# A change to a kernel

A Trainium2 kernel in raw Bass. Each change is traced through the code before it is run; then its result is given, and at the end why.

## The inputs

From the reference program:

~~~python
D_MODEL = 1024
BATCH = 1
SEQ = 512
DEPTH = 1
SSD_EXPAND = 2
D_INNER = SSD_EXPAND * D_MODEL
SSD_HEAD_DIM = 64
SSD_HEADS = D_INNER // SSD_HEAD_DIM
SSD_GROUPS = 8
SSD_STATE = 128
SSD_CONV = 5
SSD_CHUNK = 128
CONV_DIM = D_INNER + 2 * SSD_GROUPS * SSD_STATE
ATTN_HEAD_DIM = 64
ATTN_Q_HEADS = D_MODEL // ATTN_HEAD_DIM
ATTN_KV_HEADS = 4
ATTN_WIDTH = ATTN_Q_HEADS * ATTN_HEAD_DIM
KV_WIDTH = ATTN_KV_HEADS * ATTN_HEAD_DIM
WINDOW = 128
BLOCK = 128
N_BUCKETS = 32
MAX_DISTANCE = 128
D_FF = 4 * D_MODEL
EPS = 1e-6
IN_SPLITS = (D_INNER, CONV_DIM, 2 * SSD_HEADS, ATTN_WIDTH, KV_WIDTH, KV_WIDTH, 2 * D_MODEL)
N_IN = sum(IN_SPLITS)
DEPTH_2 = 2
N_A_LAYERS = DEPTH_2 // 2
N_B_LAYERS = DEPTH_2 - N_A_LAYERS
CHUNK = 128
A_WIDTH = 2 * D_MODEL
A_GROUPS = 8
A_GROUP_CH = A_WIDTH // A_GROUPS
HEAD_DIM = 64
N_Q_HEADS = D_MODEL // HEAD_DIM
N_KV_HEADS = 4
Q_PER_KV = N_Q_HEADS // N_KV_HEADS
B_WIDTH = N_Q_HEADS * HEAD_DIM
KV_WIDTH_2 = N_KV_HEADS * HEAD_DIM
def setup_inputs(seed=0):
    out = dict(first_inputs(seed))
    for name, value in second_inputs(seed + 1).items():
        if name != "x":
            out[name + "_2"] = value
    return out
def setup_inputs(seed=0):
    import zlib
    import numpy as np
    out = dict(_drawn_inputs(seed))
    spreads = {}
    factors = {'attn_sink': 8.0, 'a_ln_g_2': 3.626, 'a_ln_b_2': 8.0}
    for name, (base, spread) in spreads.items():
        noise = np.random.default_rng([zlib.crc32(name.encode()), seed]).standard_normal(out[name].shape)
        drawn = base * np.exp(spread * noise) if base else spread * noise
        out[name] = __import__('jax').numpy.asarray(drawn.astype(out[name].dtype))
    for name, factor in factors.items():
        out[name] = (out[name] * factor).astype(out[name].dtype)
    return out
~~~

## The kernel

This version passes the check below. Parts that the changes do not touch are left out, as marked.

~~~python
from contextlib import ExitStack
import math
import numpy as np
import concourse.bass as bass
from concourse import mybir
F32 = mybir.dt.float32
FR = mybir.dt.float32r
ALU = mybir.AluOpType
ACT = mybir.ActivationFunctionType
AX = mybir.AxisListType
P = 128
TOK = 512
NT = TOK // P
DM = 1024
KT = DM // P
NCOL = 512
DI = 2048
G = 8
R = 4
HP = 64
GW = R * HP
NH = G * R
NQ = 16
# ... lines 24 to 36 stand in the diff
                  ("conv_w", 160), ("conv_b", 32), ("d_skip", 32), ("a_log", 64), ("dt_bias", 64),
                  ("sink1", 16), ("sink2", 16), ("b_s", 8), ("b_gate", 16)):
    PC[_name] = _n
    _n += _w
# ... lines 41 to 45 left out
        self.eng, self.sem, self.n, self.i, self.n0, self.per = eng, sem, 0, None, 0, 0
# ... lines 47 to 62 left out
def two_blocks(nc, d, out):
    ctx = ExitStack()
    with ctx:
        map_start = (nc.sbuf_base + 31) // 32 * 32
        def at(name, offset, shape, dt=F32):
            return nc.alloc_sbuf_tensor_at(name, shape, dt, offset=map_start + offset)
        def sem(name):
            return ctx.enter_context(nc.semaphore(name))
        KB = 1024
        A0, B0, W0, RAW0, X0, R0, C0 = 0, 32 * KB, 96 * KB, 128 * KB, 144 * KB, 160 * KB, 198 * KB
        a_hi = at("a_hi", A0, [P, KT, TOK], FR)
        a_lo = at("a_lo", A0 + 16 * KB, [P, KT, TOK], FR)
# ... lines 75 to 87 left out
        small = at("small", c_at + 4 * KB + 512, [P, 80])
# ... lines 89 to 93 left out
        def col(name, i, n=1):
            return par[:, PC[name] + i:PC[name] + i + n]
# ... lines 96 to 170 left out
        vv = at("vv", B0 + 32 * KB, [P, NT, DI])
        y_hi = [[at(f"y_hi{j}_{k}", o + k * w, [P, TOK], FR) for k in range(4)]
                for j, (o, w) in enumerate(((B0 + 24 * KB, 2 * KB), (R0 + 16 * KB, 2 * KB), (B0 + 34 * KB, 8 * KB)))]
        y_lo = [[at(f"y_lo{j}_{k}", o + k * w, [P, TOK], FR) for k in range(4)]
# ... lines 175 to 182 stand in the diff
        ln_b = at("ln_b", R0 + 24 * KB, [P, DI])
        wsT = at("wsT", R0 + 32 * KB, [P, G, P])
        junk2 = at("junk2", B0 + 24 * KB, [P, DI])
        ws_cur = at("ws_cur", R0 + 36 * KB, [P, 2, P])
        class Spare:
            def __init__(self, name, hi, lo):
                self.tiles_hi = [at(f"{name}_hi{k}", o, [P, NCOL], FR) for k, o in enumerate(hi)]
                self.tiles_lo = [at(f"{name}_lo{k}", o, [P, NCOL], FR) for k, o in enumerate(lo)]
            def hi(self, k):
                return self.tiles_hi[k][:, :]
            def lo(self, k):
# ... lines 194 to 199 left out
        mb = [ctx.enter_context(nc.psum_tensor(f"main{m}", [P, 512], F32)) for m in range(4)]
# ... lines 201 to 203 left out
        raw_landed = [sem(f"raw_landed{q}") for q in range(4)]
        hi_done = sem("hi_done")
        lo_done = sem("lo_done")
        step_done = sem("step_done")
        bank_full = sem("bank_full")
        bank_free = sem("bank_free")
        def one_up(count):
            return count + 1
        def load_quarter(eng, p, q, skipped=0):
            if isinstance(p, int):
                src = d["w_stream"][p - skipped, q]
            else:
                src = d["w_stream"][bass.ds(p - skipped, 1), q].rearrange("o p n -> p (o n)")
            eng.dma_start(raw[:, 2 * q:2 * q + 2, :].rearrange("p k n -> p (k n)"), src) \
               .then_inc(raw_landed[q], 16)
        def make_hi(eng, p, k, first=False):
# ... lines 220 to 224 left out
        def make_lo(eng, p, k):
            eng.wait_ge(hi_done, p * 8 + k + 1)
            eng.tensor_tensor(w_lo[:, k, :], raw[:, k, :], w_hi[:, k, :].bitcast(F32),
                              ALU.subtract).then_inc(lo_done, 1)
# ... lines 229 to 242 left out
        def main_step(eng, p, k, act_hi, act_lo, feature_major, og, first=True, last=True, free_wait=True,
                      before=None, after=None):
# ... lines 245 to 264 left out
        def part_step(eng, p, k, act_hi, act_lo, feature_major, og, part, first=True, last=True, spare=None):
# ... lines 266 to 287 left out
        def wait_full(eng, p, og, m):
            if m < 3:
                eng.wait_ge(bank_full, og * 3 + m + 1)
            else:
                eng.wait_ge(step_done, p * 8 + 8)
        slot_landed = [sem(f"slot_landed{m}") for m in range(NT)]
# ... lines 294 to 336 left out
            def at(self, i):
                return i % KT, slice(i // KT * 2 * P, i // KT * 2 * P + 2 * P)
# ... lines 339 to 363 left out
        class RowNorm:
# ... lines 365 to 392 left out
            def root(self, m):
                return small[:, self.s + m:self.s + m + 1]
# ... lines 395 to 404 left out
        minus_half = small[:, 0:1]
# ... lines 406 to 551 left out
        class Attention:
# ... lines 553 to 557 left out
            def span(self, c):
                lo = max(c - 1, 0)
                hi = min(c + (1 if self.w == 384 else 0), NT - 1)
                return lo, hi - lo + 1, (lo - (c - 1)) * P
            def act_take_kv(self, eng, p, og):
                for m in range(4):
                    wait_full(eng, p, og, m)
                    dst = kt_sb[:, m, :] if m < 2 else vt_sb[:, m - 2, :]
# ... lines 566 to 597 left out
            def dve_take_q(self, eng, j, ms):
                for m in ms:
                    for half in range(2):
                        rows, other = slice(half * HP, half * HP + HP), slice(HP - half * HP, 2 * HP - half * HP)
                        eng.wait_ge(q_hi, j * 8 + (self.b * 8 + 2 * m + half + 1))
                        lo = eng.scalar_tensor_tensor(self.q_hl[half][other, m, :], mb[m][rows, :], self.q_scale(j, half * 4 + m),
                                                      self.q_hl[half][rows, m, :].bitcast(F32), ALU.mult, ALU.subtract)
                    lo.then_inc(bank_free, 1)
            def pe_logits(self, eng, j, t, c, og):
# ... lines 607 to 624 left out
                lo, nb, off = self.span(c)
# ... lines 626 to 632 left out
            def pe_turn_p(self, eng, j, t, c):
                n = j * 32 + (self.b * 32 + t * 4 + c)
                lo, nb, off = self.span(c)
# ... lines 636 to 642 left out
            def pe_values(self, eng, j, t, c):
                half = t // 4
                n = j * 32 + (self.b * 32 + t * 4 + c)
                lo, nb, off = self.span(c)
# ... lines 647 to 658 left out
            def dve_logits(self, eng, j, t, cs=range(NT)):
                for c in cs:
                    n = j * 32 + (self.b * 32 + t * 4 + c)
                    lo, nb, off = self.span(c)
# ... lines 663 to 668 left out
                    bias, scale = (bias8[:, t], -1.0) if self.w == 384 else (dist, self.slope(j, t))
# ... lines 670 to 682 left out
            def act_exp(self, eng, j, t, cs):
# ... lines 684 to 689 left out
                for c in cs:
                    lo, nb, off = self.span(c)
# ... lines 692 to 715 left out
            def act_turned(self, eng, j, t, cs=range(NT)):
                for c in cs:
                    n = j * 32 + (self.b * 32 + t * 4 + c)
                    lo, nb, off = self.span(c)
# ... lines 720 to 782 left out
        norm2 = RowNorm(2, None, junk, 12)
# ... lines 784 to 910 left out
            def add(m):
                if m < 3:
                    res.dve_wait_gain(dve, m)
                res.dve_add_one(dve, m)
                res.wait_new(dve, m)
# ... lines 916 to 964 left out
        ln_landed, ws_landed, ws_masked = sem("ln_landed"), sem("ws_landed"), sem("ws_masked")
        v_mean, v_sq, v_ms, v_rs, v_norm = sem("v_mean"), sem("v_sq"), sem("v_ms"), sem("v_rs"), sem("v_norm")
        sp_full, sp_y = sem("sp_full"), sem("sp_y")
        yt_turned, yt_hi, yt_ready = sem("yt_turned"), sem("yt_hi"), sem("yt_ready")
# ... lines 969 to 971 left out
        def ao(k):
# ... lines 973 to 985 left out
        def x_landing(c):
            return 16 * (c + 2 + (c > 2))
        pair_sum = sem("pair_sum")
        pair_full = sem("pair_full")
        taken = [sem(f"taken{j}") for j in range(7)]
        g_sum, g_hi, g_ready = sem("g_sum"), sem("g_hi"), sem("g_ready")
        v_fn, uz_fn = sem("v_fn"), sem("uz_fn")
        f_sum, set_hi, set_ready = sem("f_sum"), sem("set_hi"), sem("set_ready")
        x_kept = sem("x_kept")
        FROM_A, FROM_C, FROM_B, FROM_D = 0, 4, 8, 12
        PAIR_SRC = (FROM_A, FROM_C, FROM_A, FROM_D, FROM_B, FROM_A, FROM_C)
        SUM3, SUM2, SUM4, SUM1 = 0, 2, 4, 6
# ... lines 998 to 1004 stand in the diff
            return raw_x[:, i:i + n, :] if i < 8 else raw[:, i - 8:i - 8 + n, :]
        def pair_hi(eng, c, t):
            base, j, kk = 8 * P_PAIR[c], t // 4, t % 4
            if kk % 2 == 0:
                if PAIR_SUM[j] is None:
                    if PAIR_SRC[j] < 8:
                        eng.wait_ge(slot_landed[PAIR_SRC[j] // 2 + kk // 2], x_landing(c))
                    else:
# ... lines 1013 to 1019 stand in the diff
            eng.wait_ge(hi_done, base + t + 1)
            eng.tensor_tensor(w_lo[:, t % 8, :], pair_tile(t // 4, t % 4)[:, 0, :], w_hi[:, t % 8, :].bitcast(F32),
                              ALU.subtract).then_inc(lo_done, 5 if t == 27 else 1)
        block = ctx.enter_context(nc.Block())
        @block.sync
        def _(sp):
            for m in range(NT):
                sp.wait_ge(slot_landed[m], 16)
            for q in range(4):
                load_quarter(sp, 0, q)
            for semaphore in (logits, biased, values, exp_done, den_done, p_in, att_out, f_ready, sp_y, yt_turned, yt_ready, z_gate, sp_full):
                sp.sem_inc(semaphore, 1)
            with sp.Fori(1, P_IN[2] + 1) as p:
                for q in range(4):
                    sp.wait_ge(lo_done, (p - 1) * 8 + 2 * q + 2)
                    load_quarter(sp, p, q)
            def load_pair(c, i):
                to = raw_x[:, 2 * i:2 * i + 2, :] if i < 4 else raw[:, 2 * i - 8:2 * i - 6, :]
                sp.dma_start(to.rearrange("p k n -> p (k n)"), d["w_pairs"][c, i]).then_inc(slot_landed[i] if i < 4 else side_landed[i % 2], 16)
            def load_x(m):
                sp.dma_start(x_res[:, m, :], x_dram[m]).then_inc(slot_landed[m], 16)
            sp.wait_ge(op1.turned, 2 * KT)
            sp.wait_ge(norm_sq, 2 * NT)
            for m in range(NT):
                res1.wait_new(sp, m)
                sp.dma_start(x_dram[m], x_res[:, m, :]).then_inc(x_kept, 16)
            sp.wait_ge(x_kept, 16 * NT)
# ... lines 1047 to 1059 stand in the diff
                def next_raw(q):
# ... lines 1061 to 1071 stand in the diff
                for i in range(2):
                    sp.wait_ge(lo_done, base + 22 + 2 * i)
                    x_slot(c, i)
                    next_raw(2 + i)
                for i in range(2, 4):
                    sp.wait_ge(lo_done, base + 22 + 2 * i)
                    x_slot(c, i)
                if c < 2:
# ... lines 1080 to 1085 stand in the diff
                            sp.wait_ge(lo_done, (p - 1) * 8 + 2 * q + 2)
                            load_quarter(sp, p, q, 12)
                    sp.wait_ge(op2.turned, 2 * KT)
                    sp.wait_ge(norm_sq, 3 * NT)
                    for m in range(NT):
                        res2.wait_new(sp, m)
                        sp.dma_start(x_dram[m], x_res[:, m, :]).then_inc(x_kept, 16)
                    sp.wait_ge(x_kept, 32 * NT)
                    for i in range(4):
                        load_pair(3, i)
# ... lines 1096 to 1102 stand in the diff
            sp.wait_ge(stored, 16 * NT)
        @block.gpsimd
        def _(pool):
            pool.memset(minus_half, -0.5).then_inc(half_set, 1)
# ... lines 1107 to 1119 left out
            def ssd_pool(gp, half):
# ... lines 1121 to 1127 left out
                pool.tensor_tensor(y_group(g).rearrange("p c (r q) -> p c r q", r=R), x_tok[:, :, :].rearrange("p c (r q) -> p c r q", r=R),
                                   skip[:, :, :].unsqueeze(3).broadcast_to((P, NT, R, HP)), ALU.mult).then_inc(skip_done, 1)
# ... lines 1130 to 1154 left out
            pool.tensor_tensor(f, f, minus_half.broadcast_to((P, (G - NORMED) * NT)), ALU.pow).then_inc(y_rs, 1)
# ... lines 1156 to 1161 left out
            for c in range(3):
# ... lines 1163 to 1165 left out
                for t in range(28):
                    pair_lo(pool, c, t)
            with pool.Fori(P_IN[7], P_V) as p:
                for k in range(KT):
                    make_lo(pool, p, k)
# ... lines 1171 to 1183 stand in the diff
            pool_turn(pool, res3, norm3, P_KV2, spare3)
            with pool.Fori(P_KV2 + 1, NPAN) as p:
                for k in range(KT):
                    make_lo(pool, p, k)
# ... lines 1188 to 1190 left out
        def _(act):
            ch = Chain(act, act_chain)
            def hi(p, ks=range(KT), first=False):
                for k in ks:
                    make_hi(act, p, k, first)
            def load(dst, src, signal):
                act.dma_start(dst, src).then_inc(signal, 16)
# ... lines 1198 to 1204 left out
            norm0.act(act, lambda e, m: e.wait_ge(slot_landed[m], 16))
# ... lines 1206 to 1236 left out
            def centre(g, taken, pair):
                two = TILES[2 * pair:2 * pair + 2]
                act.wait_ge(bank_free, taken + (max(two) + 1))
                for m in two:
                    act.activation(u_acc[:, m, :], u_raw[:, m, :], ACT.Identity, bias=par[:, bass.ds(g * 4 + (PC["conv_b"] + m), 1)],
                                   scale=par[:, bass.ds(g * 20 + (PC["conv_w"] + m * 5 + 2), 1)]).then_inc(centred, 1)
# ... lines 1243 to 1302 left out
            def ssd_act(gp, half):
# ... lines 1304 to 1326 left out
                taken = gp * 12 + (4, 12)[half]
# ... lines 1328 to 1510 left out
            norm2.act_wait_root(act, 2)
# ... lines 1512 to 1515 left out
            left, right = slice(0, 2 * P), slice(2 * P, 4 * P)
            def split_g(count, dst, src):
                act.wait_ge(g_sum, count)
                act.activation(dst, src, ACT.Copy).then_inc(g_hi, 1)
            def pair_his(c, t0, t1):
                for t in range(t0, t1):
                    pair_hi(act, c, t)
            def wait_product(c, j, q):
                if q == 0:
                    act.wait_ge(pair_full, 7 * c + j + 1)
                else:
                    act.wait_ge(step_done, 8 * P_PAIR[c] + 4 * j + 4)
            pair_his(3, 0, 1)
            split_g(4, gs[2][0][:, :, :], g_odd[:, :, right])
            split_g(5, gs[1][0][:, :, :], g_even[:, :, left])
            pair_his(3, 1, 3)
            split_g(6, gs[4][0][:, :, :], g_odd[:, :, left])
            pair_his(3, 3, 7)
# ... lines 1534 to 1541 stand in the diff
                    m = 2 * half + q
                    v = vv[:, m, n * NCOL:(n + 1) * NCOL]
                    act.activation(v, v, ACT.Gelu_apprx_tanh, scale=norm2.root(m),
                                   accum_out=small[:, 64 + n * 4 + m:65 + n * 4 + m]).then_inc(v_fn, 1)
# ... lines 1546 to 1561 stand in the diff
                               accum_out=small[:, 60 + m:61 + m]).then_inc(v_sq, 1)
# ... lines 1563 to 1572 stand in the diff
                for q in range(2):
                    m = 2 * half + q
                    act.activation(dst[:, m, :], dst[:, m, :], func, scale=norm2.root(m)).then_inc(uz_fn, 1)
# ... lines 1576 to 1628 stand in the diff
            for k in range(7):
                hi(P_A2O + 1, [k])
                for t in TURN_AT.get(k, ()):
                    y_round(3, t)
# ... lines 1633 to 1671 left out
        def _(pe):
            def panel(p, og, operand, feature_major, ready=None, first=True, last=True, free_wait=True, aux=None, k_off=0):
                for k in range(KT):
                    if ready is not None:
                        pe.wait_ge(*ready(k))
                    h, l = operand(k + k_off)
                    main_step(pe, p, k, h, l, feature_major, og, first, last, free_wait)
                    if aux is not None:
                        aux(k)
# ... lines 1681 to 1721 left out
            for k in range(KT):
                pe.wait_ge(op0.ready, k + 1)
                both, first = wdt[:, k, :, :].rearrange("p a h -> p (a h)"), wdt[:, k, 0, :]
# ... lines 1725 to 1800 left out
            for n in range(2):
                for kp in range(2):
                    def under(k, n=n, kp=kp):
# ... lines 1804 to 1807 left out
                    panel(P_SSD + 2 * n + kp, O_SSD + n, fo, True, ready=lambda k, kp=kp: (op_y.ready, 8 * kp + k + 1),
                          first=(kp == 0), last=(kp == 1), k_off=8 * kp, aux=under)
# ... lines 1810 to 1830 left out
            def heads(att, op, j, p, og):
                for t in range(KT):
                    def before(m):
# ... lines 1834 to 1852 left out
            for k in range(KT):
                if k == 0:
                    main_step(pe, P_GA, k, *ao(k), True, O_GA, before=before_ga, after=after_ga)
                else:
                    main_step(pe, P_GA, k, *ao(k), True, O_GA)
            pe.wait_ge(att_out, one_up(NQ))
            panel(P_GA + 1, O_GA + 1, ao, True, aux=lambda k: op_o1.pe(pe, [2 * k, 2 * k + 1]) if k < 4 else None)
            panel(P_AO, O_AO, bo, True, ready=lambda k: (op_o1.ready, k + 1))
# ... lines 1861 to 1867 stand in the diff
                    pe.wait_ge(lo_done, base + t + 1)
                    if kk == 0 and j >= 2:
                        pe.wait_ge(taken[j - 2], 2 * c + 2)
                    if kk == 0 and before is not None:
# ... lines 1872 to 1877 stand in the diff
                                           skip_group_check=not begin)
                        if q == 0 and kk == 3:
                            mm.then_inc(pair_full, 1)
                    mm.then_inc(step_done, 5 if t == 27 else 1)
                    if at_tile is not None:
                        at_tile(t)
            def set_tile(c, part, rows):
                def operand(kk, cols):
                    pe.wait_ge(set_ready, 16 * c + 4 * part - 4 + kk + 1)
# ... lines 1887 to 1890 left out
            def pair_chunk(c):
# ... lines 1892 to 1896 left out
                pair_product(c, 5, set_tile(c, 3, 0))
                pair_product(c, 6, set_tile(c, 2, 1))
            def a_tile(k0, rows):
                return lambda kk, cols: tuple(x[:, k0 + kk, rows * 2 * P + cols.start:rows * 2 * P + cols.stop] for x in (a_hi, a_lo))
# ... lines 1901 to 1909 stand in the diff
                pair_product(c, 2, g_tile(2), None, at_tile)
# ... lines 1911 to 1917 stand in the diff
                s_hi, s_lo = set1 if k < 4 else set2
                return s_hi[:, k % 4, :], s_lo[:, k % 4, :]
            head_panel(op1, res1, P_IN[0], O_MLP, ao, True, spare1, root_of=norm1)
            for c in range(3):
# ... lines 1922 to 1926 left out
            pe.wait_ge(taken[5], 6)
            pe.wait_ge(taken[6], 6)
# ... lines 1929 to 1932 left out
            def gmlp_under(j):
                def aux(k):
                    if k == 0:
                        pe.wait_ge(v_norm, (2, 2, 4, 4)[j] * NT)
                        pe.wait_ge(ws_masked, j + 1)
                        pe.wait_ge(yt_ready, one_up(j * 4))
                        pe.wait_ge(sp_y, one_up(j * 4))
                    for c in MIX_AT.get(k, ()):
                        for g2 in range(2):
                            x = pe.matmul(ab[c][:, g2 * GW:(g2 + 1) * GW], ws_cur[:, g2, :], vv[:, c, j * NCOL + g2 * GW:j * NCOL + g2 * GW + GW],
                                          start=True, stop=True)
                        x.then_inc(sp_full, 1)
                    for t in TURN_AT.get(k, ()):
                        if t == 0:
                            pe.wait_ge(sp_y, one_up(j * 4 + 4))
                        if t >= 2:
                            pe.wait_ge(yt_ready, one_up(j * 4 + t - 1))
                        for c in range(NT):
# ... lines 1951 to 1965 stand in the diff
                under(k)
            panel(P_A2O + 1, O_A2O, yo, False, first=False, ready=lambda k: (yt_ready, one_up(8 + k + 1)), k_off=8)
            panel(P_A2O + 2, O_A2O + 1, yo, False, last=False)
            tail_panel(P_A2O + 3, O_A2O + 1, yo, first=False, k_off=8, turn=(op3, norm3))
# ... lines 1970 to 1998 left out
        def _(dve):
# ... lines 2000 to 2227 left out
            left, right = slice(0, 2 * P), slice(2 * P, 4 * P)
# ... lines 2229 to 2241 left out
            def w_sum3(c, h):
                dve.wait_ge(side_landed[h], 32 * (c + 1))
                b, dd = raw[:, 2 * h:2 * h + 2, :], raw[:, 4 + 2 * h:6 + 2 * h, :]
                dve.tensor_tensor(b, dd, b, ALU.subtract).then_inc(pair_sum, 1)
# ... lines 2246 to 2334 left out
            dve.wait_ge(taken[5], 6)
            dve.wait_ge(taken[6], 6)
            res2.dve_take(dve, 0, add=True, og=O_MLP + 8, p=P_OUT)
            for m in range(NT):
                dve.wait_ge(slot_landed[m], x_landing(2) + 16)
            res2.dve_gain(dve, ch, 0)
            dve_turn_late(dve, ch, res2, norm2, op2, O_MLP + 9, P_OUT + 1)
            dve.wait_ge(step_done, 8 * P_V)
            dve.wait_ge(op2.ready, 2 * KT)
            dve.tensor_tensor(g_even[:, :, :], a_hi[:, 0:4, :].bitcast(F32), a_lo[:, 0:4, :].bitcast(F32), ALU.add).then_inc(g_sum, 1)
            dve.tensor_tensor(g_odd[:, :, :], a_hi[:, 4:8, :].bitcast(F32), a_lo[:, 4:8, :].bitcast(F32), ALU.add).then_inc(g_sum, 1)
            dve.wait_ge(g_sum, 2)
            dve.tensor_tensor(g_even[:, :, right], g_even[:, :, left], g_even[:, :, right], ALU.subtract).then_inc(g_sum, 1)
            dve.wait_ge(g_sum, 3)
            dve.tensor_tensor(g_odd[:, :, right], g_odd[:, :, right], g_even[:, :, right], ALU.subtract).then_inc(g_sum, 1)
            dve.wait_ge(g_sum, 4)
            dve.tensor_tensor(g_even[:, :, left], g_odd[:, :, right], g_even[:, :, left], ALU.add).then_inc(g_sum, 1)
            dve.tensor_tensor(g_odd[:, :, left], g_odd[:, :, left], g_odd[:, :, right], ALU.subtract).then_inc(g_sum, 1)
# ... lines 2353 to 2368 stand in the diff
            w_sum1(3, 1)
# ... lines 2370 to 2377 stand in the diff
                dve.wait_ge(bank_free, 4 * (O_V + 2))
                dve.wait_ge(v_fn, 6)
                dve.wait_ge(taken[6], 8)
                s4 = [small[:, 64 + 4 * n:68 + 4 * n] for n in range(4)]
                ch(dve.tensor_tensor(s4[0], s4[0], s4[1], ALU.add))
                ch(dve.tensor_tensor(s4[2], s4[2], s4[3], ALU.add))
                ch(dve.tensor_tensor(s4[0], s4[0], s4[2], ALU.add))
                dve.tensor_scalar(small[:, 16:20], s4[0], -1.0 / DI, None, ALU.mult).then_inc(v_mean, 1)
            def v_ready():
                dve.wait_ge(v_sq, NT)
                v = small[:, 60:64]
                dve.tensor_scalar(v, v, 1.0 / DI, EPS, ALU.mult, ALU.add).then_inc(v_ms, 1)
            def v_norm_cols(c0):
                c = slice(c0, c0 + 2 * NCOL)
                for m in range(NT):
                    part = vv[:, m, c]
                    ch.count(dve.scalar_tensor_tensor(part, part, small[:, 16 + m:17 + m], ln_g[:, c], ALU.add, ALU.mult))
                for m in range(NT):
                    ch.wait(NT - 1 - m)
                    part = vv[:, m, c]
                    dve.scalar_tensor_tensor(part, part, small[:, 60 + m:61 + m], ln_b[:, c], ALU.mult, ALU.add).then_inc(v_norm, 2)
            def mask_ws(j):
                if j:
                    dve.wait_ge(sp_full, one_up(j * 4))
                dve.tensor_tensor(ws_cur[:, :, :], wsT[:, 2 * j:2 * j + 2, :], mask_u.unsqueeze(1).broadcast_to((P, 2, P)), ALU.mult).then_inc(ws_masked, 1)
# ... lines 2403 to 2410 stand in the diff
                    ch.wait(0)
                    dve.tensor_tensor(sz2[:, c, :], sz2[:, c, :], gu[:, c, :], ALU.mult).then_inc(sp_y, 1)
            def y_rest(j, ks):
# ... lines 2414 to 2457 stand in the diff
            dve.wait_ge(step_done, 8 * P_KV2 + 8)
            dve.wait_ge(dist_landed, 16)
            for j in range(2):
                att2.dve_take_k(dve, j)
                att2.dve_query(dve, ch, j, op_o2 if j else None)
                def take_z(m):
                    wait_full(dve, j * 2 + (P_QZ + 1), j * 2 + (O_QZ + 1), m)
                    dve.tensor_copy(zt[:, m, :], mb[m][:, :]).then_inc(bank_free, 1)
# ... lines 2466 to 2501 left out
def weight_stream(w):
    win = w["w_in"][0]
    panels = []
    def add(m, rows=0):
        m = m[rows:rows + DM]
        panels.append(m.reshape(4, 2, P, NCOL).transpose(0, 2, 1, 3).reshape(4, P, 2 * NCOL))
# ... lines 2508 to 2510 left out
    def col(m, i, n=NCOL):
        return m[:, i:i + n]
# ... lines 2513 to 2533 left out
    for i in range(8):
        add(col(w["w_mlp_in"][0], i * NCOL))
    for n in range(2):
        add(col(w["w_mlp_out"][0], n * NCOL), 3 * DM)
# ... lines 2538 to 2543 stand in the diff
    add(np.concatenate([w["w_k_2"], w["w_v_2"]], axis=1))
    b_in = w["b_w_in_2"][0]
    for j in range(2):
        add(q_cols(b_in[:, 0:1024], j))
        add(col(b_in, 1024 + j * NCOL))
    for n in range(2):
        add(col(w["b_w_out_2"][0], n * NCOL))
    assert len(panels) == NSTREAM
    return np.stack(panels)
# ... lines 2553 to 2559 stand in the diff
              for n in (0, NCOL) for r in (0, NCOL)]
    return np.concatenate(blocks)
def packed_params(w):
    par = np.zeros((P, NPAR), np.float32)
# ... lines 2564 to 2599 left out
~~~

## The check

Each version is built for the chip and then run in the instruction-level simulator with its race detector on. The run must end, and the outputs must be finite and agree with the reference within bounds. A version can fail by a data race, a semaphore race, a deadlock, NaN or inf, wrong values, a read of memory that it has not written, or a refusal by the build. The simulator fills memory that was never written with NaN and refuses most reads of bytes that still belong to an earlier tile.

## Change 1, to the kernel above

~~~diff
--- before.py
+++ after.py
@@ -24,13 +24,13 @@
 EPS = 1e-6
 NEG = -1.0e30
 P_X0, P_Z, P_KV, P_SSD, P_QG, P_GA, P_AO, P_WO = 0, 2, 12, 13, 17, 21, 23, 25
-P_MLP, P_V, P_UZ, P_A2O, P_KV2, P_QZ, P_BO, NPAN = 27, 49, 55, 71, 75, 76, 80, 82
+P_MLP, P_V, P_UZ, P_A2O, P_KV2, P_QZ, P_BO, NPAN = 27, 49, 55, 69, 73, 74, 78, 80
 P_IN = (27, 28, 29, 34, 35, 40, 41, 46)
-P_PAIR = (30, 36, 42, 51, 55, 59, 63, 67)
+P_PAIR = (30, 36, 42, 51, 57, 61, 65)
 P_OUT = 47
-NSTREAM = 50
+NSTREAM = 52
 O_X0, O_Z, O_KV, O_SSD, O_QG, O_GA, O_AO, O_WO = 0, 2, 12, 13, 15, 19, 21, 23
-O_MLP, O_V, O_A2O, O_KV2, O_QZ, O_BO = 25, 35, 37, 39, 40, 44
+O_MLP, O_V, O_UZ, O_A2O, O_KV2, O_QZ, O_BO = 25, 35, 37, 39, 41, 42, 46
 PC = {}
 _n = 0
 for _name, _w in (("pre_mix", 8), ("pre_mlp", 8), ("a_pre", 8), ("kv_norm", 8), ("b_pre", 8), ("ssd_norm", 16),
@@ -175,8 +175,11 @@
                 for j, (o, w) in enumerate(((B0 + 32 * KB, 8 * KB), (R0 + 24 * KB, 2 * KB), (B0 + 36 * KB, 8 * KB)))]
         g_even = at("g_even", B0 + 24 * KB, [P, 4, TOK])
         g_odd = at("g_odd", R0, [P, 4, TOK])
+        s3_all = at("s3_all", B0 + 32 * KB, [P, 4, 4 * TOK], FR)
+        gs3 = [s3_all[:, :, 3 * TOK + i * 2 * P:3 * TOK + (i + 1) * 2 * P] for i in range(2)]
         gs = {n: [at(f"gs{n}_{part}", B0 + (8 * i + 4 * h) * KB, [P, 4, 2 * P], FR) for h, part in enumerate(("hi", "lo"))]
               for i, n in enumerate((1, 2, 4))}
+        gs[3] = gs3
         gu = at("gu", R0, [P, NT, NCOL])
         sz2 = at("sz2", R0 + 8 * KB, [P, NT, NCOL])
         ln_g = at("ln_g", R0 + 16 * KB, [P, DI])
@@ -998,7 +1001,7 @@
         PAIR_SUM = (None, None, SUM2, None, SUM3, SUM1, SUM4)
         NEAR, FAR, LOW, HIGH = (ab[0], ab[1]), (ab[2], ab[3]), (mb[0], mb[1]), (mb[2], mb[3])
         def bank_pair(c, j):
-            x, z = (NEAR, FAR) if c < 4 else ((LOW, HIGH) if c % 2 == 0 else (HIGH, LOW))
+            x, z = (NEAR, FAR) if c < 4 else ((HIGH, LOW) if c % 2 == 0 else (LOW, HIGH))
             return x if j % 2 == 0 else z
         def pair_tile(j, kk, n=1):
             i = PAIR_SRC[j] + kk
@@ -1013,7 +1016,7 @@
                         eng.wait_ge(side_landed[kk // 2], 32 * (c + 1))
                 else:
                     eng.wait_ge(pair_sum, 8 * c + PAIR_SUM[j] + kk // 2 + 1)
-            eng.wait_ge(step_done, base + t - (15 if c > 3 and 4 <= t < 8 else 7))
+            eng.wait_ge(step_done, base + t - (15 if c > 4 and 4 <= t < 8 else 7))
             eng.activation(w_hi[:, t % 8, :], pair_tile(j, kk)[:, 0, :], ACT.Copy).then_inc(hi_done, 5 if t == 27 else 1)
         def pair_lo(eng, c, t):
             base = 8 * P_PAIR[c]
@@ -1047,13 +1050,13 @@
             for i in range(4):
                 load_pair(0, i)
             def x_slot(c, i):
-                if c in (2, 7):
+                if c in (2, 6):
                     load_x(i)
                 else:
                     load_pair(c + 1, i)
-            for c in range(8):
+            for c in range(7):
                 base = 8 * P_PAIR[c]
-                if c < 4:
+                if c < 5:
                     for q in range(4):
                         sp.wait_ge(lo_done, base - 8 + 2 * q + 2)
                         load_pair(c, 4 + q)
@@ -1061,11 +1064,14 @@
                     if c < 3:
                         sp.sem_inc(raw_landed[q], 64)
                         load_quarter(sp, P_IN[2 * c + 3], q, 4 * c + 4)
-                    elif c < 7:
+                    elif c == 3:
+                        sp.sem_inc(raw_landed[q], 64)
+                        load_quarter(sp, P_UZ, q, 16)
+                    elif c < 6:
                         load_pair(c + 1, 4 + q)
                     else:
-                        sp.sem_inc(raw_landed[q], 320)
-                        load_quarter(sp, P_A2O, q, 32)
+                        sp.sem_inc(raw_landed[q], 192)
+                        load_quarter(sp, P_A2O, q, 28)
                 for q in range(2):
                     sp.wait_ge(lo_done, base + 18 + 2 * q)
                     next_raw(q)
@@ -1080,6 +1086,10 @@
                     for q in range(4):
                         sp.wait_ge(lo_done, P_IN[2 * c + 3] * 8 + 2 * q + 2)
                         load_quarter(sp, P_IN[2 * c + 3] + 1, q, 4 * c + 4)
+                if c == 3:
+                    for q in range(4):
+                        sp.wait_ge(lo_done, P_UZ * 8 + 2 * q + 2)
+                        load_quarter(sp, P_UZ + 1, q, 16)
                 if c == 2:
                     with sp.Fori(P_OUT, P_V + 2) as p:
                         for q in range(4):
@@ -1096,7 +1106,7 @@
             with sp.Fori(P_A2O + 1, NPAN) as p:
                 for q in range(4):
                     sp.wait_ge(lo_done, (p - 1) * 8 + 2 * q + 2)
-                    load_quarter(sp, p, q, 32)
+                    load_quarter(sp, p, q, 28)
             for m in range(NT):
                 res4.wait_new(sp, m)
                 sp.dma_start(out[0, m * P:(m + 1) * P, :], x_res[:, m, :]).then_inc(stored, 16)
@@ -1171,13 +1181,19 @@
             pool_turn_late(pool, res2, norm2, P_V, spare2)
             for k in range(KT):
                 make_lo(pool, P_V + 1, k)
-            for c in range(3, 8):
+            for t in range(28):
+                pair_lo(pool, 3, t)
+            for k in range(KT):
+                make_lo(pool, P_UZ, k)
+            for k in range(KT):
+                make_lo(pool, P_UZ + 1, k)
+                if k == 1:
+                    pool.wait_ge(v_ms, 1)
+                    v = small[:, 60:64]
+                    pool.tensor_tensor(v, v, minus_half.broadcast_to((P, NT)), ALU.pow).then_inc(v_rs, 1)
+            for c in range(4, 7):
                 for t in range(28):
                     pair_lo(pool, c, t)
-                    if c == 4 and t == 21:
-                        pool.wait_ge(v_ms, 1)
-                        v = small[:, 60:64]
-                        pool.tensor_tensor(v, v, minus_half.broadcast_to((P, NT)), ALU.pow).then_inc(v_rs, 1)
             with pool.Fori(P_A2O, P_KV2) as p:
                 for k in range(KT):
                     make_lo(pool, p, k)
@@ -1534,8 +1550,7 @@
             for m in range(NT):
                 take_v(1, m)
             pair_his(3, 7, 8)
-            act.wait_ge(step_done, 8 * (P_V + 1) + 8)
-            split_g(3, a_hi[:, 0:4, right], g_even[:, :, right])
+            split_g(3, gs[3][0], g_even[:, :, right])
             def v_gelu(j, n, half):
                 act.wait_ge(taken[j], 8)
                 for q in range(2):
@@ -1546,16 +1561,16 @@
             pair_his(3, 8, 18)
             v_gelu(1, 2, 0)
             pair_his(3, 18, 28)
-            pair_his(4, 0, 2)
+            hi(P_UZ, [0, 1])
             v_gelu(5, 3, 0)
             v_gelu(5, 3, 1)
-            pair_his(4, 2, 3)
+            hi(P_UZ, [2])
             for q in range(2):
                 wait_product(3, 6, q)
                 m = 2 + q
                 act.activation(vv[:, m, 2 * NCOL:3 * NCOL], bank_pair(3, 6)[q][:, :], ACT.Gelu_apprx_tanh, scale=norm2.root(m),
                                accum_out=small[:, 72 + m:73 + m]).then_inc(taken[6], 1)
-            pair_his(4, 3, 8)
+            hi(P_UZ, range(3, KT))
             def square_v(m):
                 act.wait_ge(*((v_sq, m) if m else (v_mean, 1)))
                 act.activation(junk2[:, :], vv[:, m, :], ACT.Square, bias=small[:, 16 + m:17 + m],
@@ -1563,10 +1578,10 @@
             def copy_product(c, j, dst, half):
                 for q in range(2):
                     wait_product(c, j, q)
-                    if j == 0 and c > 4:
-                        act.wait_ge(sp_y, one_up(4 * (c - 4) - 3 + q))
-                    elif j == 2 and c > 4:
-                        act.wait_ge(yt_turned, one_up(4 * (c - 4)))
+                    if j == 0:
+                        act.wait_ge(sp_y, one_up(4 * (c - 4) + 1 + q))
+                    elif j == 2:
+                        act.wait_ge(yt_turned, one_up(4 * (c - 3)))
                     act.activation(dst[:, 2 * half + q, :], bank_pair(c, j)[q][:, :], ACT.Copy).then_inc(taken[j], 1)
             def uz_act(c, j, dst, half, func):
                 act.wait_ge(taken[j], 2 * c + 2)
@@ -1576,53 +1591,56 @@
             def y_round(j, t):
                 act.wait_ge(yt_turned, one_up(j * 4 + t + 1))
                 act.activation(y_dst(j, t, 0), ab[t % 2][:, :], ACT.Copy).then_inc(yt_hi, 1)
-            for c in range(4, 8):
-                j = c - 4
+            def take_uz(n, dst, func):
+                for m in range(NT):
+                    wait_full(act, P_UZ + n, O_UZ + n, m)
+                    act.activation(dst[:, m, :], mb[m][:, :], func, scale=norm2.root(m)).then_inc(bank_free, 1)
+            hi(P_UZ + 1, [0])
+            for m in range(NT):
+                square_v(m)
+                hi(P_UZ + 1, [m + 1])
+            hi(P_UZ + 1, [5, 6])
+            take_uz(0, gu, ACT.Gelu_apprx_tanh)
+            act.activation(small[:, 2:3], minus_half, ACT.Silu)
+            hi(P_UZ + 1, [7])
+            pair_his(4, 0, 7)
+            take_uz(1, sz2, ACT.Silu)
+            act.activation(small[:, 1:2], minus_half, ACT.Gelu_apprx_tanh)
+            pair_his(4, 7, 8)
+            for c in range(4, 7):
+                j = c - 3
                 pair_his(c, 8, 13)
-                if j == 0:
-                    square_v(0)
-                    copy_product(c, 0, gu, 0)
-                    pair_his(c, 13, 15)
-                    square_v(1)
-                    pair_his(c, 15, 17)
-                    square_v(2)
-                    pair_his(c, 17, 18)
-                    copy_product(c, 2, sz2, 0)
-                    square_v(3)
-                    pair_his(c, 18, 20)
-                    uz_act(c, 1, gu, 0, ACT.Gelu_apprx_tanh)
-                else:
-                    copy_product(c, 0, gu, 0)
-                    pair_his(c, 13, 15)
-                    y_round(j - 1, 0)
-                    pair_his(c, 15, 16)
-                    uz_act(c, 1, gu, 0, ACT.Gelu_apprx_tanh)
-                    pair_his(c, 16, 17)
-                    y_round(j - 1, 1)
-                    pair_his(c, 17, 18)
-                    y_round(j - 1, 2)
-                    y_round(j - 1, 3)
-                    copy_product(c, 2, sz2, 0)
-                    pair_his(c, 18, 20)
+                copy_product(c, 0, gu, 0)
+                pair_his(c, 13, 15)
+                y_round(j - 1, 0)
+                pair_his(c, 15, 16)
+                uz_act(c, 1, gu, 0, ACT.Gelu_apprx_tanh)
+                pair_his(c, 16, 17)
+                y_round(j - 1, 1)
+                pair_his(c, 17, 18)
+                y_round(j - 1, 2)
+                y_round(j - 1, 3)
+                copy_product(c, 2, sz2, 0)
+                pair_his(c, 18, 20)
                 act.activation(small[:, 2:3], minus_half, ACT.Silu)
                 pair_his(c, 20, 25)
                 copy_product(c, 4, sz2, 1)
                 pair_his(c, 25, 28)
-                if c < 7:
+                if c < 6:
                     pair_his(c + 1, 0, 2)
                 else:
                     hi(P_A2O, [0, 1])
                 uz_act(c, 5, sz2, 1, ACT.Silu)
                 uz_act(c, 5, sz2, 0, ACT.Silu)
                 act.activation(small[:, 1:2], minus_half, ACT.Gelu_apprx_tanh)
-                if c < 7:
+                if c < 6:
                     pair_his(c + 1, 2, 3)
                 else:
                     hi(P_A2O, [2])
                 for q in range(2):
                     wait_product(c, 6, q)
                     act.activation(gu[:, 2 + q, :], bank_pair(c, 6)[q][:, :], ACT.Gelu_apprx_tanh, scale=norm2.root(2 + q)).then_inc(taken[6], 1)
-                if c < 7:
+                if c < 6:
                     pair_his(c + 1, 3, 8)
                 else:
                     hi(P_A2O, range(3, KT))
@@ -1861,7 +1879,7 @@
             panel(P_AO + 1, O_AO + 1, bo, True)
             panel(P_WO, O_WO, ao, False, ready=lambda k: (mix_ready, k + 1))
             tail_panel(P_WO + 1, O_WO + 1, ao, turn=(op1, res1))
-            def pair_product(c, j, operand, before=None, at_tile=None):
+            def pair_product(c, j, operand, before=None, at_tile=None, before_next=None):
                 base, banks, begin = 8 * P_PAIR[c], bank_pair(c, j), j in (0, 1, 3, 5)
                 for kk in range(4):
                     t = 4 * j + kk
@@ -1872,6 +1890,8 @@
                         pe.wait_ge(*before)
                     wh, wl = w_hi[:, t % 8, :], w_lo[:, t % 8, :]
                     for q in range(2):
+                        if kk == 0 and q == 1 and before_next is not None:
+                            pe.wait_ge(*before_next)
                         hq, lq = operand(kk, slice(q * P, q * P + P))
                         for n, (lhs, rhs) in enumerate(((hq, wh), (hq, wl), (lq, wh))):
                             mm = pe.matmul(banks[q][:, :], lhs, rhs, start=(begin and kk == 0 and n == 0), stop=(kk == 3 and n == 2),
@@ -1901,9 +1921,10 @@
             def g_tile(n):
                 return lambda kk, cols: (gs[n][0][:, kk, cols], gs[n][1][:, kk, cols])
             def gmlp_pair(c, at_tile=None):
-                first = {3: (taken[6], 6), 4: (bank_free, 4 * (O_V + 2))}.get(c, (taken[5], 2 * c))
-                second = {3: (taken[5], 6), 4: (bank_free, 4 * (O_V + 2))}.get(c, (taken[6], 2 * c))
-                pair_product(c, 0, a_tile(0, 0), first, at_tile)
+                first = {3: (taken[6], 6), 4: (bank_free, 4 * (O_UZ + 2) - 1)}.get(c, (taken[5], 2 * c))
+                first_next = {4: (bank_free, 4 * (O_UZ + 2))}.get(c)
+                second = {3: (taken[5], 6), 4: (bank_free, 4 * (O_UZ + 2))}.get(c, (taken[6], 2 * c))
+                pair_product(c, 0, a_tile(0, 0), first, at_tile, first_next)
                 pair_product(c, 1, a_tile(4, 0), second, at_tile)
                 if c == 3:
                     pe.wait_ge(g_ready, 3)
@@ -1911,7 +1932,7 @@
                 pair_product(c, 3, g_tile(4), None, at_tile)
                 if c == 3:
                     pe.wait_ge(g_ready, 4)
-                pair_product(c, 4, a_tile(0, 1), None, at_tile)
+                pair_product(c, 4, g_tile(3), None, at_tile)
                 pair_product(c, 5, g_tile(1), None, at_tile)
                 pair_product(c, 6, a_tile(4, 1), None, at_tile)
             def fm(k):
@@ -1951,15 +1972,16 @@
                             x = pe.transpose(ab[t % 2][:, c * P:c * P + P], sz2[:, c, t * P:t * P + P], ident)
                         x.then_inc(yt_turned, 1)
                 return aux
-            gmlp_pair(4)
-            for c in range(5, 8):
-                under = gmlp_under(c - 5)
+            panel(P_UZ, O_UZ, ao, False)
+            panel(P_UZ + 1, O_UZ + 1, ao, False)
+            for c in range(4, 7):
+                under = gmlp_under(c - 4)
                 gmlp_pair(c, lambda t, under=under: under(t // 2) if t % 2 == 0 and t < 14 else None)
             def after_pair(m):
                 if m == 0:
-                    pe.wait_ge(taken[5], 16)
+                    pe.wait_ge(taken[5], 14)
                 elif m == 2:
-                    pe.wait_ge(taken[6], 16)
+                    pe.wait_ge(taken[6], 14)
             under = gmlp_under(3)
             for k in range(KT):
                 main_step(pe, P_A2O, k, *yo(k), False, O_A2O, True, False, before=after_pair if k == 0 else None)
@@ -2353,16 +2375,16 @@
             def split_lo(count, dst, src, of):
                 dve.wait_ge(g_hi, count)
                 dve.tensor_tensor(dst, src, of.bitcast(F32), ALU.subtract).then_inc(g_ready, 1)
+            split_lo(1, gs[2][1][:, :, :], g_odd[:, :, right], gs[2][0][:, :, :])
+            split_lo(2, gs[1][1][:, :, :], g_even[:, :, left], gs[1][0][:, :, :])
+            split_lo(3, gs[4][1][:, :, :], g_odd[:, :, left], gs[4][0][:, :, :])
             w_sum3(3, 0)
             w_sum3(3, 1)
-            split_lo(1, gs[2][1][:, :, :], g_odd[:, :, right], gs[2][0][:, :, :])
-            split_lo(2, gs[1][1][:, :, :], g_even[:, :, left], gs[1][0][:, :, :])
             w_sum2(3, 0)
-            split_lo(3, gs[4][1][:, :, :], g_odd[:, :, left], gs[4][0][:, :, :])
             w_sum2(3, 1)
             w_sum4(3, 0)
             w_sum4(3, 1)
-            split_lo(4, a_lo[:, 0:4, right], g_even[:, :, right], a_hi[:, 0:4, right])
+            split_lo(4, gs[3][1], g_even[:, :, right], gs[3][0])
             take_product(3, 0, v_out(0, 2), False)
             w_sum1(3, 0)
             take_product(3, 1, v_out(0, 2), True)
@@ -2370,8 +2392,6 @@
             take_product(3, 2, v_out(0, 3), False)
             take_product(3, 3, v_out(0, 3), True)
             take_product(3, 4, v_out(1, 3), False)
-            w_sum3(4, 0)
-            w_sum3(4, 1)
             take_product(3, 5, v_out(0, 3), True, "early")
             take_product(3, 5, v_out(1, 3), True)
             def v_stats():
@@ -2403,8 +2423,11 @@
             def spatial(j, cs):
                 for c in cs:
                     dve.wait_ge(sp_full, one_up(j * 4 + c + 1))
-                    dve.wait_ge(uz_fn, 6 * j + 6)
-                    dve.wait_ge(taken[6], 2 * (j + 4) + 2)
+                    if j:
+                        dve.wait_ge(uz_fn, 6 * j)
+                        dve.wait_ge(taken[6], 2 * (j + 3) + 2)
+                    else:
+                        dve.wait_ge(bank_free, 4 * (O_UZ + 2))
                     for g2 in range(2):
                         u = gu[:, c, g2 * GW:(g2 + 1) * GW]
                         ch.count(dve.scalar_tensor_tensor(u, ab[c][:, g2 * GW:(g2 + 1) * GW], col("b_s", j * 2 + g2), u, ALU.add, ALU.mult))
@@ -2414,44 +2437,40 @@
                 for k in ks:
                     dve.wait_ge(yt_hi, j * 4 + k + 1)
                     dve.tensor_tensor(y_dst(j, k, 1), ab[k % 2][:, :], y_dst(j, k, 0).bitcast(F32), ALU.subtract).then_inc(yt_ready, 1)
+            v_stats()
             dve.wait_ge(ws_landed, 16)
-            for c in range(4, 8):
-                j = c - 4
+            mask_ws(0)
+            v_ready()
+            dve.wait_ge(ln_landed, 32)
+            dve.wait_ge(v_rs, 1)
+            v_norm_cols(0)
+            v_norm_cols(2 * NCOL)
+            w_sum3(4, 0)
+            w_sum3(4, 1)
+            for c in range(4, 7):
+                j = c - 3
                 w_sum2(c, 0)
-                if j == 0:
-                    v_stats()
-                else:
-                    spatial(j - 1, (0, 1))
+                spatial(j - 1, (0, 1))
                 w_sum2(c, 1)
-                if j:
-                    spatial(j - 1, (2, 3))
+                spatial(j - 1, (2, 3))
                 take_product(c, 1, t_out(gu, 0), True)
                 w_sum4(c, 0)
                 w_sum4(c, 1)
-                if j:
-                    y_rest(j - 1, (0, 1))
+                y_rest(j - 1, (0, 1))
                 w_sum1(c, 0)
                 w_sum1(c, 1)
-                if j:
-                    y_rest(j - 1, (2, 3))
+                y_rest(j - 1, (2, 3))
                 take_product(c, 3, t_out(sz2, 0), True)
                 mask_ws(j)
-                if j == 0:
-                    v_ready()
-                    dve.wait_ge(ln_landed, 32)
-                    dve.wait_ge(v_rs, 1)
-                    v_norm_cols(0)
-                elif j == 1:
-                    v_norm_cols(2 * NCOL)
                 take_product(c, 5, t_out(sz2, 0), True, "early")
                 take_product(c, 5, t_out(sz2, 1), True)
-                if c < 7:
+                if c < 6:
                     w_sum3(c + 1, 0)
                     w_sum3(c + 1, 1)
             spatial(3, range(NT))
             y_rest(3, range(4))
             for m in range(NT):
-                dve.wait_ge(slot_landed[m], x_landing(7) + 16)
+                dve.wait_ge(slot_landed[m], x_landing(6) + 16)
             res3.dve_take(dve, 0)
             res3.dve_gain(dve, ch, 0)
             dve_turn(dve, ch, res3, norm3, op3, O_A2O + 1, P_A2O + 3)
@@ -2538,6 +2557,8 @@
     a_in = w["a_w_in_2"][0]
     for n in range(2):
         add(col(a_in, 2048 + n * NCOL))
+    add(col(a_in, 0))
+    add(col(a_in, 4096))
     for n in range(2):
         for kp in range(2):
             add(col(w["a_w_out_2"][0], n * NCOL), kp * DM)
@@ -2553,7 +2574,7 @@
 def weight_pairs(w):
     out, a_in = w["w_mlp_out"][0], w["a_w_in_2"][0]
     pairs = [out[c * DM:(c + 1) * DM] for c in range(3)] + [a_in[:, 3072:4096]]
-    pairs += [np.concatenate([a_in[:, j * NCOL:(j + 1) * NCOL], a_in[:, 4096 + j * NCOL:4096 + (j + 1) * NCOL]], axis=1) for j in range(4)]
+    pairs += [np.concatenate([a_in[:, j * NCOL:(j + 1) * NCOL], a_in[:, 4096 + j * NCOL:4096 + (j + 1) * NCOL]], axis=1) for j in range(1, 4)]
     return np.stack([pair_stream(m) for m in pairs])
 def pair_stream(m):
     blocks = [m[r:r + NCOL, n:n + NCOL].reshape(2, 2, P, NCOL).transpose(0, 2, 1, 3).reshape(2, P, 2 * NCOL)
~~~

### Trace

1. Hunks in order.
 - Constants: `P_UZ` panels are 55 and 56, `P_PAIR` has seven entries (57, 61, 65 last), `P_A2O` is 69, `NPAN` 80, `NSTREAM` 52, and `O_UZ` = 37 is added.
 - Buffers: `s3_all` at `B0 + 32 * KB`, `[P, 4, 4 * TOK]` FR; `gs3` is two column slices of it; `gs[3] = gs3`.
 - `bank_pair`: HIGH and LOW are swapped for c >= 4. `pair_hi`: the 15 now applies for `c > 4`.
 - sync: seven pairs, `P_UZ` and `P_UZ + 1` loaded after pair 3, skips 16 and 28, `raw_landed` raised by 64 and 192.
 - gpsimd: `make_lo` for the two UZ panels, `v_rs` moved there.
 - ACT: `split_g(3, gs[3][0], ...)`, `take_uz`, pairs 4 to 6 with `j = c - 3`.
 - PE: `before_next`, product 4 reads `g_tile(3)`, two `panel(P_UZ...)`.
 - DVE: splits reordered, `split_lo(4, gs[3][1], ...)`, v statistics and normalisation ahead of pair 4, `spatial` thresholds.
 - Host: two panels added to the stream, pairs 1 to 3 kept.

2. Stream numbering. `P_V` = 49 and 50 with skip 12 are stream entries 37 and 38. `load_quarter(sp, P_UZ, q, 16)` gives 55 - 16 = 39, then 40. `P_A2O` with skip 28 gives 69 - 28 = 41, and the last is 79 - 28 = 51, so 52 entries. The host adds v's two panels, then `col(a_in, 0)` and `col(a_in, 4096)`, then the output panels, in the same order. The numbering closes.

3. `raw_landed` counts. Four skipped panels are 64 = 4 * 16 per quarter at pair 3; pairs 4 to 6 skip twelve panels, 192 = 12 * 16. Pair 3 fills 51..54 and pairs 4, 5, 6 fill 57..68, so `P_A2O` = 69 follows. The counts close.

4. Banks between `P_UZ + 1` and pair 4. The panels use `mb`; `take_uz` frees four banks per panel in order m = 0..3. Pair 4 product 0 uses (HIGH), mb[2] first, after `4 * (O_UZ + 2) - 1` = 155 frees, which covers m = 2. Before q = 1 (mb[3]) `before_next` waits for 156, all four. Product 1 on LOW waits for 156 too. The bank reuse closes.

5. Could ACT lock against PE around `pair_his(4, 0, 7)`, which precedes `take_uz(1, ...)`? With base 8 * 57 = 456, t = 6 waits for `step_done` at 455, the seventh step of panel 56. That panel needs banks freed by `take_uz(0)`, which is earlier on ACT, and `hi(P_UZ + 1, [7])`, also earlier. t = 7 waits for 456 and follows `take_uz(1)`. No cycle appears here.

6. Bytes of the new operand. `vv = at("vv", B0 + 32 * KB, [P, NT, DI])` has rows of 2048 words, four of them. `s3_all` has the same base and row length. `gs3[0]` is columns 1536 to 1791 and `gs3[1]` columns 1792 to 2047 of every row. So `gs[3]` is exactly `vv[:, kk, 3 * NCOL:4 * NCOL]` for kk = 0..3. Legal for the matmul by layout: free step 1, FR view. The question is when column block n = 3 of `vv` is first used as `vv`.

7. Who writes block 3 of `vv`? `v_gelu(5, 3, half)` works in place on `vv[:, m, n * NCOL:(n + 1) * NCOL]` with `m = 2 * half + q`, after `taken[5]`. Its arguments (1, 2, 0), (5, 3, 0), (5, 3, 1) match the DVE calls `v_out(0, 2)`, `v_out(0, 3)`, `v_out(1, 3)`, so `v_out(half, n)` names tokens 2*half and 2*half + 1 of block n. The body of `v_out` is left out, but the in-place GELU has no other source for this block: pair 3 is `a_in[:, 3072:4096]`, v columns 1024 to 2047, blocks 2 and 3.
 Hence `take_product(3, 2, v_out(0, 3), False)` and `take_product(3, 3, v_out(0, 3), True)` both write `vv[:, 0:2, 1536:2048]`, which is `gs[3]` hi and lo for kk = 0 and 1.

8. When does PE read `gs[3]`? In `gmlp_pair(3)` the order is products 0, 1, 2, 3, then `pe.wait_ge(g_ready, 4)`, then `pair_product(c, 4, g_tile(3), ...)`. Product 4 at kk = 0 meets `pe.wait_ge(taken[j - 2], 2 * c + 2)`, that is `taken[2]` at 8. Product 2 accumulates into the x banks (`begin` is only j in 0, 1, 3, 5), so its partial sum must be taken before product 4 adds to those banks.
 Consequence one: the DVE write for product 2 is ordered before PE's read, and the operand for kk = 0 and 1 is already replaced by v partial sums. The splits (ACT `split_g(3)`, DVE `split_lo(4)`) ran earlier, before `take_product(3, 0)`.

9. Consequence two concerns product 3. DVE runs `take_product(3, 3, v_out(0, 3), True)` after `take_product(3, 2, ...)`; it needs product 3's banks full, by `pair_full` or `step_done`. PE has finished product 3 when it starts product 4. PE's product 4 needs `taken[2]`, its weight tiles and `g_ready`; it does not wait for `taken[3]`, since that wait belongs to product 5 (`taken[j - 2]`, j = 5). DVE's take of product 3 cannot depend on product 4 having read: product 3's completion is its natural input, and its completion signal is what product 5 needs.
 So PE reads `gs[3][0][:, 0, ...]` and `gs[3][1][:, 0, ...]` while DVE may update `vv[:, 0, 1536:2048]`, and the same for row 1. The architecture page of the Trainium skill states that engines run in parallel and only a semaphore makes a cross-engine dependency. No wait on the printed lines orders these two. This is a data race on SBUF bytes.

10. Could weight waits on PE order it indirectly? Product 4 tile t = 16 waits for `lo_done`, produced by gpsimd after ACT's `pair_hi`. With `PAIR_SUM[4]` = SUM3, ACT waits for `pair_sum` 8 * 3 + 0 + 1 = 25. `w_sum3(3, ...)` runs on DVE before `take_product(3, 0)`, hence long before product 3's take. ACT's `v_gelu(1, 2, 0)`, between t = 17 and t = 18, waits only for `taken[1]`. None of these passes through `taken[3]`, so the suspicion stands.

11. Remaining takes. `take_product(3, 4, v_out(1, 3), False)` writes rows 2 and 3; for q = 0 it follows `pair_full` of product 4, by which time kk = 2 reads of both q are issued earlier and PE matmuls complete in order; row 3 follows the product's last step. The `"early"` take of product 5 follows product 4 on PE. Those are ordered; only product 3's take is not.

12. Elsewhere: `spatial(0, ...)` waits for all UZ banks free (156), so `gu` and `sz2` are complete; `after_pair` at 14 equals 2 * 6 + 2. The host drops pair 0 because the UZ panels carry those columns. `gs[1]`, `gs[2]` and `gs[4]` stay below `B0 + 24 * KB`, clear of `vv`.

13. Weighing. Two faults share one overlay. The product 2 take certainly destroys half of `gs[3]` before product 4. The product 3 take is unordered against product 4's reads of the same bytes; the race detector meets this in the middle of the run, before any output is compared. The forecast is a data race.

Verdict before the run: it fails with a data race (chance of passing: 4 in 100).

### Result

The version failed with a data race.

~~~text
RaceCondition: Single-core race (core 0)
WRITE(vv_164) without proper synchronization with prior op READ(s3_all_191) which is PE instruction #5633, but this WRITE is only synchronized with PE instructions through #5629.
Prior Instruction I-11937 :  PE Matmult wait:S[taken2]>=8 out=[dt.float32@aux0_set:[[512, 128], [1, 512]]] in=[dt.float32r@w_hi_51_set:[[4096, 128], [1, 512]], dt.float32r@s3_all_191_set+1536:[[8192, 128], [1, 128]]] start_tensor_calc=False stop_tensor_calc=False tile_size=(128, 128) tile_position=(0, 0) 
Current Instruction I-17527 : DVE TensorTensor wait:S[pair_full]>=25 out=[dt.float32@vv_164_set+1536:[[8192, 128], [1, 512]]] in=[dt.float32@vv_164_set+1536:[[8192, 128], [1, 512]], dt.float32@aux2_set:[[512, 128], [1, 512]]] op=AluOpType.add  update:S[taken3]++1
~~~

## Trying a fix

Step 9 found this race: the message's READ of s3_all_191 at +1536 is PE's product 4 matmul behind taken2>=8, and the unordered WRITE of vv_164 at +1536 is the product 3 take raising taken3. The operand needs other bytes, and must also last through pairs 4 to 6.

~~~diff
--- before.py
+++ after.py
@@ -176,6 +176,5 @@
         g_even = at("g_even", B0 + 24 * KB, [P, 4, TOK])
         g_odd = at("g_odd", R0, [P, 4, TOK])
-        s3_all = at("s3_all", B0 + 32 * KB, [P, 4, 4 * TOK], FR)
-        gs3 = [s3_all[:, :, 3 * TOK + i * 2 * P:3 * TOK + (i + 1) * 2 * P] for i in range(2)]
+        gs3 = [at(f"gs3_{part}", R0 + (8 + 4 * h) * KB, [P, 4, 2 * P], FR) for h, part in enumerate(("hi", "lo"))]
         gs = {n: [at(f"gs{n}_{part}", B0 + (8 * i + 4 * h) * KB, [P, 4, 2 * P], FR) for h, part in enumerate(("hi", "lo"))]
               for i, n in enumerate((1, 2, 4))}
@@ -1551,5 +1550,5 @@
                 take_v(1, m)
             pair_his(3, 7, 8)
-            split_g(3, gs[3][0], g_even[:, :, right])
+            split_g(3, gs[3][0][:, :, :], g_even[:, :, right])
             def v_gelu(j, n, half):
                 act.wait_ge(taken[j], 8)
@@ -1605,4 +1604,8 @@
             hi(P_UZ + 1, [7])
             pair_his(4, 0, 7)
+            act.wait_ge(step_done, 8 * (P_UZ + 1) + 8)
+            for dst, src in ((a_hi, gs[3][0]), (a_lo, gs[3][1])):
+                act.activation(dst[:, 0:4, right], src[:, :, :].bitcast(F32), ACT.Copy).then_inc(g_ready, 1)
+            act.wait_ge(g_ready, 6)
             take_uz(1, sz2, ACT.Silu)
             act.activation(small[:, 1:2], minus_half, ACT.Gelu_apprx_tanh)
@@ -1931,7 +1934,7 @@
                 pair_product(c, 2, g_tile(2), None, at_tile)
                 pair_product(c, 3, g_tile(4), None, at_tile)
-                if c == 3:
-                    pe.wait_ge(g_ready, 4)
-                pair_product(c, 4, g_tile(3), None, at_tile)
+                if c in (3, 4):
+                    pe.wait_ge(g_ready, 4 if c == 3 else 6)
+                pair_product(c, 4, g_tile(3) if c == 3 else a_tile(0, 1), None, at_tile)
                 pair_product(c, 5, g_tile(1), None, at_tile)
                 pair_product(c, 6, a_tile(4, 1), None, at_tile)
@@ -2385,5 +2388,5 @@
             w_sum4(3, 0)
             w_sum4(3, 1)
-            split_lo(4, gs[3][1], g_even[:, :, right], gs[3][0])
+            split_lo(4, gs[3][1][:, :, :], g_even[:, :, right], gs[3][0][:, :, :])
             take_product(3, 0, v_out(0, 2), False)
             w_sum1(3, 0)
~~~

Pair 3 reads its operand from the 8 KiB of sz2, first written by take_uz(1). After step_done 456 no panel needs a_hi and a_lo whole until op3 fills them anew, so ACT copies the operand there for pairs 4 to 6; g_ready 6 orders the PE reads and the reuse of sz2. The wait follows all hi tiles of panel 56 and take_uz(0), so no cycle appears. Risk: a left-out tile alive in R0 + 8 KB, or a hidden fault in the rearranged takes. Chance of passing: 77 in 100.

The patched version passed the check.

The passing run bears out the cause: with `gs[3]` at `R0 + 8 * KB`, no take of pair 3 writes bytes that its product 4 reads; `take_uz(1, ...)` writes them later, behind the new wait for `step_done`. The fault is cured, and no report names a left-out tile in those 8 KiB. The patched version was not run on a chip. The patch gives up `g_tile(3)` in pairs 4 to 6; `take_uz(1, ...)` now starts behind panel 56's last step and two copies. No hunk was tested alone.

## Why change 1 failed

A matmul operand must keep its bytes until its last read, and only a semaphore orders another engine's write after that read. The architecture page of the Trainium skill calls unsynchronised concurrent access a real hazard, so on a chip product 4 could read bytes that the product 3 take has already changed. Before the change, product 4 read `a_tile(0, 1)`, split into `a_hi` and `a_lo` behind the panels of v, where no v take writes.

The trace in hindsight. Steps 7 to 9 decided it: the overlay, the product 2 take ordered before the read, and the product 3 take that nothing orders against it.

Steps 7 and 9 inferred the bodies of `v_out` and `take_product`, which are left out. The message settles both for row 0 of product 3's take. The words "cannot depend" in step 9 are too strong: product 4 does not wait for `taken[3]`, so that take could have waited for product 4's reads. The message shows it behind `pair_full` at 25, product 3's signal, and synchronized with PE only through #5629, so the race of step 9 stands.

Step 12 left out one consequence: `gmlp_pair` also uses `g_tile(3)` for pairs 4 to 6, when block 3 holds v after GELU and normalisation. Those pairs would then read v there in place of their operand (not run).

The other fault of step 13, the product 2 take destroying rows 0 and 1, is absent from the patched version, where `gs[3]` lies outside `vv`.

To carry over. When an operand is moved onto bytes of a tile that is still to be filled, list every write of those bytes that is not ordered before the operand is filled, and find what puts each one after the operand's last read, counting the reads in every later loop trip that names the operand.
